# A change to a kernel

A Trainium2 kernel in Tile. Each change is traced through the code before it is run; then its result is given, and at the end why.

## The inputs

From the reference program:

~~~python
D_MODEL = 2048
BATCH = 1
SEQ = 256
DEPTH = 4
N_MIXERS = 3
RMS_EPS = 1e-6
RWKV_HEAD_DIM = 64
RWKV_HEADS = D_MODEL // RWKV_HEAD_DIM
DECAY_LORA = 96
AAA_LORA = 96
MV_LORA = 64
RWKV_LN_EPS = 64e-5
ATT_HEAD_DIM = 128
DILATED_CONFIG = ((128, 1), (512, 4), (2048, 16))
ATT_GROUPS = len(DILATED_CONFIG)
ATT_HEADS_PER_GROUP = D_MODEL // (2 * ATT_HEAD_DIM)
ATT_BRANCH = ATT_HEADS_PER_GROUP * ATT_HEAD_DIM
ATT_QKV = 3 * ATT_GROUPS * ATT_BRANCH
ATT_BLOCK = 128
ROPE_THETA = 500000.0
ROPE_DIM = ATT_HEAD_DIM // 4
POOL_WINDOWS = (2, 4, 8, 16)
POOL_WIDTH = D_MODEL
POOL_GROUP = POOL_WIDTH // len(POOL_WINDOWS)
kernel_name = "hybrid_rwkv7_dilated_attn_pool_trunk"
~~~

The reference program's inputs, by name, type and shape:

~~~text
x: float32 [1, 256, 2048]
positions: int32 [1, 256]
norm_w: float32 [4, 2048]
a_mu: float32 [2, 6, 2048]
a_w_in: float32 [2, 4, 2048, 2048]
a_w0: float32 [2, 2048]
a_w1: float32 [2, 2048, 96]
a_w2: float32 [2, 96, 2048]
a_a0: float32 [2, 2048]
a_a1: float32 [2, 2048, 96]
a_a2: float32 [2, 96, 2048]
a_k_k: float32 [2, 2048]
a_k_a: float32 [2, 2048]
a_r_k: float32 [2, 32, 64]
a_lnx_w: float32 [2, 2048]
a_lnx_b: float32 [2, 2048]
a_v0: float32 [1, 2048]
a_v1: float32 [1, 2048, 64]
a_v2: float32 [1, 64, 2048]
a_w_out: float32 [2, 2048, 2048]
b_w_in: float32 [1, 2048, 10240]
b_qn_w: float32 [1, 3, 128]
b_kn_w: float32 [1, 3, 128]
b_w_out: float32 [1, 1024, 2048]
c_w_in: float32 [1, 2048, 4096]
c_w_grp: float32 [1, 4, 512, 512]
c_scale: float32 [1, 2048]
c_w_out: float32 [1, 2048, 2048]
~~~

## The kernel

This version passes the check below. Parts that the changes do not touch are left out, as marked.

~~~python
import math
from contextlib import ExitStack
import numpy as np
import concourse.bass as bass
import concourse.tile as tile
from concourse import mybir
F32 = mybir.dt.float32
F32R = mybir.dt.float32r
I32 = mybir.dt.int32
AF = mybir.ActivationFunctionType
ALU = mybir.AluOpType
P = 128
D = 2048
S = 256
KT = D // P
NB = 256
RMS_EPS = 1e-6
LN_EPS = 64e-5
C = 64
NC_ = S // C
PRIO_D = 100
HLB = 3
QNB = 512
QHEADS = QNB // 128
# ... lines 25 to 30 left out
GROUPS = 3
DILATIONS = (1, 4, 16)
WINDOWS = (128, 512, 2048)
HEAD = 128
AHEADS = 8
BRANCH = AHEADS * HEAD
ROPE_HALF = 16
POOL_WIN = (2, 4, 8, 16)
VECS = (
# ... lines 40 to 44 left out
VIX = {v: i for i, v in enumerate(VECS)}
# ... lines 46 to 48 left out
for _n, _w in (("ident", 128), ("bd", 128), ("cent", 128), ("smask", 128),
               ("eye16", 256), ("scan", 256), ("rows", 4),
# ... lines 51 to 55 left out
def shape_constants():
# ... lines 57 to 61 left out
    put("ident", np.eye(P))
    blk = (p[:, None] // 64 == p[None, :] // 64).astype(np.float32)
    put("bd", blk)
    put("cent", np.eye(P) - blk / 64.0)
    put("rows", np.stack([p % 32 < 16, p % 32 >= 16, p % 64 < 32, p % 64 >= 32], 1))
# ... lines 67 to 69 left out
    put("eye16", np.broadcast_to(np.eye(16).reshape(1, 256), (P, 256)))
    put("scan", np.broadcast_to((np.arange(S) % C != 0)[None], (P, S)))
    inv = 500000.0 ** (-np.arange(0, 2 * ROPE_HALF, 2, dtype=np.float64) / (2 * ROPE_HALF))
    rc = np.stack([1.0 / np.minimum(np.arange(16) + 1, w) for w in POOL_WIN])
    put("rcnt", np.broadcast_to(rc.reshape(1, -1), (P, 64)))
# ... lines 75 to 77 left out
    for g, (w, d) in enumerate(zip(WINDOWS, DILATIONS)):
        for tt, off, n in ((0, g * 128, 128), (1, 3 * 128 + g * 256, 256)):
            dist = (tt * 128 + q) - k[:, :n]
            ok = (dist >= 0) & (dist <= w) & (dist % d == 0)
            c2[:, off:off + n] = np.where(ok, 0.0, -1e30)
    return c1, c2, np.ascontiguousarray(np.broadcast_to(inv[None], (P, ROPE_HALF)), np.float32)
class Trunk:
    def __init__(self, tc, ins, out, ctx, layers=(0, 1, 2, 3)):
        self.tc, self.nc, self.i, self.out, self.ctx = tc, tc.nc, ins, out, ctx
        self.layers = layers
        self.queue, self.active, self.pre, self.now = [], [], [], 0.0
        nc = self.nc
        pool = lambda name, bufs=1, **k: ctx.enter_context(tc.tile_pool(name=name, bufs=bufs, **k))
        self.cp = pool("cst")
        self.wp = pool("wts")
        self.xp = pool("mix")
        self.mp = pool("small")
        self.ps = pool("psm", space=bass.MemoryType.PSUM)
        self.dp = pool("drm", space=bass.MemoryType.DRAM)
        self.H = None
        self.hid = None
        self.load = 0.0
        self.xd = [self.dp.tile([KT // 2, P, 2, S], F32, name=f"xd{i}") for i in range(3)]
        self.rd = self.dp.tile([KT // 2, P, 2, S], F32, name="rd")
        self.vd = [self.dp.tile([KT // 2, P, 2, S], F32, name=f"vd{i}") for i in range(2)]
        self.yd = self.dp.tile([KT // 2, P, 2, S], F32, name="yd")
        self.zd = [self.dp.tile([KT // 2, P, 2, S], F32, name=f"zd{i}") for i in range(2)]
# ... lines 105 to 113 stand in the diff
        nc.vector.memset(self.ones, 1.0)
        self.eps = self.cp.tile([P, 5], F32, name="eps")
        nc.vector.memset(self.eps[:, 0:1], RMS_EPS)
        nc.vector.memset(self.eps[:, 1:2], LN_EPS)
        nc.vector.memset(self.eps[:, 2:3], 0.5 * LN_SHIFT * math.log(2.0))
        nc.vector.memset(self.eps[:, 3:4], -ZMIN)
        nc.vector.memset(self.eps[:, 4:5], 1e-24 * 2.0 ** LN_SHIFT)
        self.neg24 = self.cp.tile([P, 1], F32, name="neg24")
        nc.vector.memset(self.neg24, -1e-24)
        c1 = self.cp.tile([P, C1W], F32, name="c1")
        nc.sync.dma_start(c1, self.i["c1"])
        self.c1 = c1
# ... lines 126 to 135 stand in the diff
            nc.vector.tensor_scalar(self.omka[:, l * KT:(l + 1) * KT], self.prm[:, o:o + KT],
                                    -1.0, 1.0, op0=ALU.mult, op1=ALU.add)
        self.zb = self.cp.tile([P, 5 * KT], F32, name="zb")
        for q, key in enumerate((("w0", 0), ("a0", 0), ("w0", 1), ("a0", 1), ("v0",))):
            o = ix[key] * KT
            nc.vector.tensor_scalar_add(self.zb[:, q * KT:(q + 1) * KT], self.prm[:, o:o + KT],
                                        -ZMIN)
        self.zbix = {("w0", 0): 0, ("a0", 0): 1, ("w0", 1): 2, ("a0", 1): 3, ("v0",): 4}
    def cst(self, name):
        o, w = C1[name]
        return self.c1[:, o:o + w]
    def col(self, key, j):
        o = VIX[key] * KT + j
        return self.prm[:, o:o + 1]
    def split(self, src):
# ... lines 151 to 153 left out
        nc.scalar.copy(hi, src)
# ... lines 155 to 158 left out
        made = {}
        def xs(k):
            if k // 2 not in made:
                made[k // 2] = make(k // 2 * 2)
            hi, lo = made[k // 2]
            return hi[:, k % 2], lo[:, k % 2]
        return xs
# ... lines 166 to 172 stand in the diff
        nc.scalar.copy(whi, raw)
        nc.vector.tensor_tensor(wlo, raw, whi.bitcast(F32), op=ALU.subtract)
        return whi, wlo
    def tick(self, us):
        self.now += us
        self.load = max(0.0, self.load - us * self.RATE)
        slack = 0.0
        while True:
            if self.queue and self.queue[0][1]() and all(o[1] != "A" for o in self.active):
                self.active.append([self.queue.pop(0)[0], "A", None, self.now])
# ... lines 183 to 185 left out
            due = [it for it in self.active if it[2] is None and it[3] <= self.now + slack]
            due = [it for it in due if self.load < (self.CAPC if it[1] == "C" else self.CAP)]
# ... lines 188 to 190 left out
            it = min(due, key=lambda o: (o[1] != "C", o[3]))
# ... lines 192 to 212 left out
    def linear(self, wv, n_lo, n_hi, xs, consume, kt=KT, rounds=0, wide=False, then=None):
        nc = self.nc
        blocks = list(range(n_lo, n_hi, NB))
        ch, use = [], []
        while blocks:
            cols = blocks[:2 if wide and not use else 1]
            blocks = blocks[len(cols):]
            ch += [(wv, kc, c) for kc in range(kt // 4) for c in cols]
            use += [(cols, kc, not blocks) for kc in range(kt // 4)]
        got, self.pre = self.pre, []
        assert len(got) <= len(ch)
        done = 0
        if then:
            ch += [(then[0], kc, then[1]) for kc in range(self.AHEAD)]
        own = sum(len(c) for c, _, _ in use)
        pss = None
        for n, (cols, kc, final) in enumerate(use):
# ... lines 230 to 236 left out
            for k4 in range(4):
# ... lines 238 to 245 left out
                for ps, (whi, wlo) in zip(pss, ws):
                    for m in range(2):
# ... lines 248 to 250 left out
                        for q, (a, b) in enumerate(prod):
                            nc.tensor.matmul(ps[:, m], a, b,
                                             start=(k == 0 and m == 0 and q == 0),
                                             stop=(k == kt - 1 and q == 2),
                                             skip_group_check=True)
# ... lines 256 to 260 left out
    def linear_tokens(self, wv, blocks, xs, consume, then):
        nc = self.nc
        kper, nb = wv.shape[-2:]
        ch = [(wv, kc, c) for c in blocks for kc in range(KT // kper)]
# ... lines 265 to 286 left out
    def sigmoid(self, out, z, bias=None, scale=1.0):
        nc = self.nc
        nc.scalar.activation(out, z, AF.Relu, scale=scale,
                             bias=self.eps[:out.shape[0], 3:4] if bias is None else bias)
        self.sigmoid_tail(out)
    def square(self, x, first, last, direct=False):
        nc, sp = self.nc, self.sp
        if first:
            self.acc = None
            self.ss = self.ps.tile([P, S], F32, tag="sm", name="ss", bufs=2) if direct else None
            self.ssn = 0
            self.even = False
        sq = sp.tile([P, 2, S], F32, tag="sq", name="sq", bufs=8 if direct else 2)
# ... lines 300 to 304 left out
        def add(t, stop):
            for q in range(2):
                nc.tensor.matmul(self.ss, self.ones, t[:, q], start=self.ssn == 0,
                                 stop=stop and q == 1)
                self.ssn += 1
# ... lines 310 to 315 left out
            self.ss = self.ps.tile([P, S], F32, tag="sm", name="ss", bufs=2)
# ... lines 317 to 324 left out
    def token_scales(self):
        nc = self.nc
        self.rs = self.tp.tile([P, S], F32, tag="rs", name="rs", bufs=1)
        nc.scalar.activation(self.rs, self.ss, AF.Ln, scale=1.0 / D, bias=self.eps[:, 0:1])
        nc.scalar.activation(self.rs, self.rs, AF.Exp, scale=-0.5)
        sc = self.ps.tile([P, 2, 2], F32, tag="sm", name="ssc", bufs=2)
        for tt in range(2):
# ... lines 332 to 343 left out
        nc.scalar.activation(rs, self.ss, AF.Ln, scale=1.0 / D, bias=self.eps[:, 0:1])
        nc.scalar.activation(rs, rs, AF.Exp, scale=-0.5)
# ... lines 346 to 360 left out
            x = self.mp.tile([P, 2, S], F32, tag="io", name="xx", bufs=4)
# ... lines 362 to 370 left out
        self.hid_pool = self.hid.enter_context(self.phase("hid"))
    def stored(self, li):
        def load(k):
            t = self.mp.tile([P, 2, S], F32, tag="io", name="zl", bufs=4)
# ... lines 375 to 377 left out
    def out_proj(self, wv, xs, kt, li):
        nc = self.nc
        last = li == len(self.layers) - 1
        layer = None if last else self.layers[li + 1]
        late = not last and layer % 3 != 0
        xt, xs2 = [], {}
        src = self.i["xT"] if li == 0 else self.xd[li - 1]
        def consume(j, ps):
            xo = self.mp.tile([P, 2, S], F32, tag="io", name="xo", bufs=4)
            nc.sync.dma_start(xo, src[j // 2])
            xn = (self.sp if last or late else self.hid_pool).tile([P, 2, S], F32, tag="xn", name="xn", bufs=KT // 2)
            nc.vector.tensor_tensor(xn, xo, ps, op=ALU.add)
            nc.sync.dma_start((self.out if last else self.xd[li])[j // 2], xn)
            xt.append(xn)
            if not last:
                self.square(xn, j == 0, j == KT - 2)
        def ahead(k):
# ... lines 395 to 398 left out
            for q in range(2):
                w = self.col(("norm", layer), k // 2 * 2 + q)
                nc.scalar.activation(hi[:, q], xt[k // 2][:, q], AF.Copy, scale=w)
# ... lines 402 to 409 left out
        if late:
            w2 = self.i["b_qkv" if layer % 3 == 1 else "c_w_in"][0]
            then = (w2, 0, whole, True)
        self.linear(wv, 0, D, xs, consume, kt=kt, then=then)
# ... lines 414 to 421 left out
    def mix(self, l, m, k):
        nc = self.nc
        t = self.rp.tile([P, 2, S], F32, tag="mt", name="mt", bufs=2)
        if self.H is not None:
            self.hmake(k)
        else:
            h = []
            for q in range(2):
                h.append(self.rp.tile([P, 2, S], F32, tag="hl", name="hl", bufs=HLB))
                nc.sync.dma_start(h[q], self.hd[k // 2, :, q])
        for q in range(2):
            mu = self.col(("mu", l, m), k + q)
            if self.H is None:
# ... lines 435 to 441 stand in the diff
                                               op0=ALU.mult, op1=ALU.add)
        return t
    def mixer_inputs(self, l, m):
        def make(k):
            if self.H is None:
                return self.split(self.mix(l, m, k))
            with self.tc.manual_schedule(engines={mybir.EngineType.DVE}):
# ... lines 449 to 454 left out
    def lora_in(self, l, n, pool, w2, srcs):
# ... lines 456 to 459 left out
        w2[n] = a[w2n][li_]
        wt = pool.tile([P, KT, rank], F32, tag="l1", name="l1", bufs=2)
        nc.scalar.dma_start(wt, a[w1n][li_])
        u = self.ps.tile([P, 2, rank], F32, tag="sm", name="u", bufs=2)
        for k in range(0, KT, 2):
            x = self.mix(l, m, k)
            for q in range(2):
                for tt in range(2):
                    nc.tensor.matmul(u[:, tt], x[:, q, tt * P:(tt + 1) * P], wt[:, k + q],
                                     start=(k + q + tt == 0), stop=(k + q == KT - 1),
                                     skip_group_check=True)
            yield 0.7, 0.4
        t = self.rp.tile([P, 2, rank], F32, tag="mt", name="lt", bufs=2)
        if n == "w":
            self.sigmoid(t, u, scale=2.0)
            nc.vector.tensor_scalar(t, t, 2.0, -1.0, op0=ALU.mult, op1=ALU.add)
        else:
            nc.scalar.copy(t, u)
        yield 0.0, 3.0
        tp = self.ps.tile([P, S], F32, tag="sm", name="ltp", bufs=2)
        for tt in range(2):
            nc.tensor.transpose(tp[:rank, tt * P:(tt + 1) * P], t[:, tt], self.cst("ident"))
        r = self.rp.tile([rank, S], F32, tag="ls" + n, name="ls" + n, bufs=1)
        nc.scalar.copy(r, tp[:rank])
        srcs[n] = r
    def lora_out(self, out, w2, j, src, rank, key):
        nc = self.nc
        wt = self.rp.tile([rank, 2 * P], F32, tag="l2", name="l2", bufs=2)
        nc.scalar.dma_start(wt, w2[:, j * P:(j + 2) * P])
        z = self.ps.tile([P, 2, S], F32, tag="sm", name="z", bufs=2)
        for q in range(2):
            nc.tensor.matmul(z[:, q], wt[:, q * P:(q + 1) * P], src, start=True, stop=True)
        for q in range(2):
            o = self.zbix[key] * KT + j + q
            nc.scalar.activation(out[:, q], z[:, q], AF.Relu, bias=self.zb[:, o:o + 1])
    def sigmoid_tail(self, t):
        nc = self.nc
        nc.scalar.activation(t, t, AF.Exp, scale=-1.0, bias=self.eps[:t.shape[0], 3:4])
        nc.scalar.activation(t, t, AF.Ln, bias=1.0)
        nc.scalar.activation(t, t, AF.Exp, scale=-1.0)
    def drain(self):
        while self.queue or self.active:
            self.tick(0.5)
    def rwkv(self, l, li):
# ... lines 504 to 509 stand in the diff
            def take(j, ps):
                t = io("rvo")
                nc.scalar.copy(t, ps)
                nc.scalar.dma_start(dst[j // 2], t)
                have[m].add(j)
            return take
        take_r, take_k = keep(self.rd, 0), keep(self.kd, 1)
        def take_v(j, ps):
            t = io("rvo")
            if l == 0:
                nc.scalar.copy(t, ps)
            else:
                sg = io("sgv")
                self.lora_out(sg, w2["v"], j, srcs["v"], LORA_V, ("v0",))
                self.sigmoid_tail(sg)
                nc.sync.dma_start(t, self.vd[0][j // 2])
                nc.vector.tensor_tensor(t, t, ps, op=ALU.subtract)
                nc.vector.tensor_tensor(t, t, sg, op=ALU.mult)
                nc.vector.tensor_tensor(t, t, ps, op=ALU.add)
            nc.scalar.dma_start(self.vd[l][j // 2], t)
            def turn():
                vps = self.ps.tile([P, 2, 2, 2, C], F32, tag="ch", name="vps", bufs=2)
                for tt in range(2):
                    for q in range(2):
                        nc.tensor.matmul(vps[:, tt, :, q], t[:, q, tt * P:(tt + 1) * P],
# ... lines 535 to 542 stand in the diff
        def take_g(j, ps):
            s = io("gs")
            self.sigmoid(s, ps)
            nc.vector.tensor_tensor(s, s, ps, op=ALU.mult)
            have[3].add(j)
            if j in have[4]:
                y = io("yl")
                nc.sync.dma_start(y, self.yd[j // 2])
                nc.vector.tensor_tensor(y, y, s, op=ALU.mult)
                nc.sync.dma_start(self.zd[li % 2][j // 2], y)
                have[5].add(j)
            else:
                nc.scalar.dma_start(self.gd[j // 2], s)
        zs = self.stored(li)
        with self.phase(f"lora{l}") as lp:
            xs = self.mixer_inputs(l, 0)
            self.linear(win(0), 0, 2 * NB, xs, take_r, wide=True)
            self.queue += [(self.lora_in(l, n, lp, w2, srcs), lambda: True)
                           for n in (("w", "a") if l == 0 else ("w", "a", "v"))]
            self.queue.append((self.spill(), lambda: True))
            m, lo = self.order[0][:2]
            then = (win(m), lo, self.mixer_inputs(l, m), False)
            self.part(win(0), 2 * NB, D, xs, take_r, 1 if l == 0 else 2, then)
            self.drain()
        self.H = None
# ... lines 568 to 575 stand in the diff
                if n + 1 < len(self.order):
                    m2, lo2 = self.order[n + 1][:2]
                    then = (win(m2), lo2, self.mixer_inputs(l, m2), False)
                else:
                    then = (a["a_w_out"][l], 0,
                            lambda k: zs(k) if k // 2 * 2 in have[5] else None, True)
# ... lines 582 to 602 stand in the diff
        Wi = T("Wi", [P, 2, S], 1)
        for q in range(2):
            nc.vector.tensor_tensor_scan(Wi[:, q], self.cst("scan"), sg[:, q], 0.0,
                                         op0=ALU.mult, op1=ALU.add)
        W = T("W", [P, 2, NC_, C + 1], 1)
        nc.vector.memset(W[:, :, :, 0:1], 1.0)
        nc.scalar.activation(W[:, :, :, 1:], c3(Wi), AF.Exp, scale=-DECAY)
        nc.scalar.activation(Wi, Wi, AF.Exp, scale=DECAY)
        Wc = T("Wc", [P, 2, NC_], FLY)
        nc.vector.tensor_copy(Wc, W[:, :, :, C])
        kk = T("kk", [P, 2, S], 1)
        for q in range(2):
            nc.scalar.activation(kk[:, q], kt[:, q], AF.Square, scale=self.col(("k_k", l), j + q))
        yield 0.0, 5.0
        ssp = self.ps.tile([P, 2, S], F32, tag="sm", name="ssp", bufs=2)
        nc.tensor.matmul(ssp.rearrange("p q t -> p (q t)"), self.cst("bd"),
                         kk.rearrange("p q t -> p (q t)"), start=True, stop=True)
        nrm = sg[:, 0:2]
        nc.scalar.activation(nrm, ssp, AF.Relu, bias=self.neg24)
# ... lines 622 to 830 stand in the diff
        self.cos = pool.tile([P, 2, ROPE_HALF], F32, name="cos")
        self.sin = pool.tile([P, 2, ROPE_HALF], F32, name="sin")
        with self.tc.tile_pool(name="rope", bufs=1) as tp:
            pi = tp.tile([P, 2], I32, name="pi")
            nc.scalar.dma_start(pi, self.i["pos"])
            invf = tp.tile([P, ROPE_HALF], F32, name="invf")
# ... lines 837 to 840 left out
            for tt in range(2):
                nc.vector.tensor_scalar_mul(ang[:, tt], invf, pf[:, tt:tt + 1])
            k = tp.tile([P, 2, ROPE_HALF], F32, name="k")
            big = 1.5 * 2.0 ** 23
            nc.vector.tensor_scalar(k, ang, 1.0 / (2 * math.pi), big, op0=ALU.mult, op1=ALU.add)
            nc.vector.tensor_scalar_add(k, k, -big)
            rest = 2 * math.pi
            for bits in (4, 12, 20, None):
                if bits is None:
# ... lines 850 to 853 left out
                nc.vector.scalar_tensor_tensor(ang, k, -part, ang, op0=ALU.mult, op1=ALU.add)
# ... lines 855 to 858 left out
            nc.vector.tensor_tensor(cosa, cosa, k, op=ALU.add)
# ... lines 860 to 865 left out
    def attention(self, li):
        nc, sp, tc = self.nc, self.sp, self.tc
        T = lambda tag, shape, bufs: sp.tile(shape, F32, tag=tag, name=tag, bufs=bufs)
# ... lines 869 to 876 left out
        for u in range(6):
            for q, (half, tr) in enumerate(((0, self.cos), (1, self.sin),
                                            (0, self.sin), (1, self.cos))):
                w = qkr[:, u, half * ROPE_HALF:(half + 1) * ROPE_HALF]
                nc.vector.tensor_tensor(tab[:, u, q], tr,
                                        w.unsqueeze(1).broadcast_to([P, 2, ROPE_HALF]),
# ... lines 883 to 894 left out
        heads = [2] * (AHEADS // 2)
# ... lines 896 to 900 left out
        def take(i, pss):
# ... lines 902 to 907 left out
            if part == 2:
                for tt in range(2):
                    for n, t in enumerate(tiles):
                        nc.scalar.activation(t[:, tt], pss[tt][:, n * S:(n + 1) * S], AF.Copy,
                                             scale=self.rsc[:, 0, tt:tt + 1])
# ... lines 913 to 921 left out
                    tp = self.ps.tile([P, 2, S], F32, tag="sm", name="tp", bufs=2)
# ... lines 923 to 933 left out
            t, s = (self.mp.tile([P, 2, S], F32, tag="io", name=n, bufs=4) for n in ("gt", "gs"))
# ... lines 935 to 939 left out
            z = self.mp.tile([P, 2, S], F32, tag="io", name="zg", bufs=4)
# ... lines 941 to 949 left out
    def qk_heads(self, part, g, pss, tab):
        nc, sp = self.nc, self.sp
        T = lambda tag, shape, bufs: sp.tile(shape, F32, tag=tag, name=tag, bufs=bufs)
# ... lines 953 to 955 left out
        for tt in range(2):
            sq = T("sq4", [P, QHEADS, HEAD], 2)
# ... lines 958 to 962 left out
        nc.scalar.activation(ss, ss, AF.Exp, scale=-0.5)
        qs = T("qs", [P, 2, QHEADS, HEAD], 2)
        for tt in range(2):
# ... lines 966 to 976 left out
    def attend(self, hd, ho, qkv, mask, oT):
        nc, sp = self.nc, self.sp
        T = lambda tag, shape, bufs: sp.tile(shape, F32, tag=tag, name=tag, bufs=bufs)
        qT, kT, vt = qkv
        scs = []
        for tt in range(2):
            n = P * (tt + 1)
            sc = T("sc", [P, GROUPS * S], 3)
# ... lines 985 to 988 left out
                sp_ = self.ps.tile([P, 512], F32, tag="sm", name="scp", bufs=2)
# ... lines 990 to 999 left out
            st = T("st", [P, 4], 3)
# ... lines 1001 to 1008 left out
        op = self.ps.tile([P, S], F32, tag="ch", name="op", bufs=2)
        for tt in range(2):
            sc, nb = scs[tt], GROUPS * (tt + 1)
# ... lines 1012 to 1014 left out
                tp = self.ps.tile([P, 4, P], F32, tag="sm", name="ptp", bufs=2)
                for b in range(b0, b1):
                    nc.tensor.transpose(tp[:, b - b0], sc[:, b * P:(b + 1) * P], self.cst("ident"))
# ... lines 1018 to 1020 left out
            for b in range(nb):
                g, kb = divmod(b, tt + 1)
# ... lines 1023 to 1027 left out
    def pooling(self, li):
        nc, sp = self.nc, self.sp
        T = lambda tag, shape, bufs: sp.tile(shape, F32, tag=tag, name=tag, bufs=bufs)
# ... lines 1031 to 1063 left out
        for g in range(4):
# ... lines 1065 to 1080 left out
            self.linear(wg, 0, 512, lambda k, g=g: (dhi[:, g * 4 + k], dlo[:, g * 4 + k]),
                        take_y, kt=4)
    def run(self):
# ... lines 1084 to 1098 left out
        for li, layer in enumerate(self.layers):
            kind = layer % 3
            kt = KT
# ... lines 1102 to 1106 left out
            else:
# ... lines 1108 to 1110 left out
                with self.phase(f"l{li}") as self.sp:
                    if kind == 1:
                        zs = self.attention(li)
                        wo, kt = self.i["b_w_out"][0], BRANCH // P
# ... lines 1115 to 1130 left out
_TOKENS = ["b_qkv"]
_PLAIN = ["a_w2", "a_a2", "a_v2"]
def host_layout(inputs):
# ... lines 1134 to 1137 left out
    for n in _BLOCKS + _TOKENS:
        w = g[n]
        nb, k = (QNB, 2) if n in _TOKENS else (NB, 4)
# ... lines 1141 to 1152 left out
    rows = []
# ... lines 1154 to 1186 left out
~~~

## The check

Each version is built for the chip and then run in the instruction-level simulator with its race detector on. The run must end, and the outputs must be finite and agree with the reference within bounds. A version can fail by a data race, a semaphore race, a deadlock, NaN or inf, wrong values, a read of memory that it has not written, or a refusal by the build. The simulator fills memory that was never written with NaN and refuses most reads of bytes that still belong to an earlier tile. Tile gives a tile its slot at its first write; tiles of one tag take their slots in the order in which the code first writes them, while other ready work may be reordered; a deadlock over slots is found when the kernel is built.

## Change 1, to the kernel above

~~~diff
--- before.py
+++ after.py
@@ -105,9 +105,10 @@
         self.hd = self.dp.tile([KT // 2, P, 2, 2, S], F32, name="hd")
         self.kd = self.dp.tile([KT // 2, P, 2, S], F32, name="kd")
         self.gd = self.dp.tile([KT // 2, P, 2, S], F32, name="gd")
-        self.vcd = self.dp.tile([KT // 2, S, 2 * P], F32, name="vcd")
-        self.ntd = [self.dp.tile([C, 2, 8, C], F32, name=f"ntd{i}") for i in range(2)]
-        self.pxd = [self.dp.tile([16, 64, 32], F32, name=f"pxd{i}") for i in range(2)]
+        self.bd_ = self.dp.tile([KT // 2, P, 2, S], F32, name="bd")
+        self.vcd = self.dp.tile([KT // 4, S, 2, 2, 2, C], F32, name="vcd")
+        self.ntd = [self.dp.tile([C, 2, 16, C], F32, name=f"ntd{i}") for i in range(2)]
+        self.pxd = [self.dp.tile([16, P, 32], F32, name=f"pxd{i}") for i in range(2)]
     def constants(self):
         nc = self.nc
         self.ones = self.cp.tile([P, P], F32, name="ones")
@@ -126,10 +127,6 @@
         self.prm = self.cp.tile([P, NV * KT], F32, name="prm")
         nc.sync.dma_start(self.prm, self.i["prm"])
         ix = VIX
-        n0, n1 = ix[("mu", 0, 0)], ix[("mu", 1, 5)] + 1
-        self.omm = self.cp.tile([P, 12 * KT], F32, name="omm")
-        nc.vector.tensor_scalar(self.omm, self.prm[:, n0 * KT:n1 * KT], -1.0, 1.0,
-                                op0=ALU.mult, op1=ALU.add)
         self.omka = self.cp.tile([P, 2 * KT], F32, name="omka")
         for l in range(2):
             o = ix[("k_a", l)] * KT
@@ -166,7 +163,7 @@
     def weights(self, wv, kc, n0):
         nc = self.nc
         k, nb = wv.shape[-2:]
-        raw = self.wp.tile([P, k, nb], F32, tag="raw", name="raw", bufs=4)
+        raw = self.wp.tile([P, k, nb], F32, tag="raw", name="raw", bufs=3)
         nc.sync.dma_start(raw, wv[n0 // nb, kc])
         whi = self.wp.tile([P, k, nb], F32R, tag="whi", name="whi", bufs=3)
         wlo = self.wp.tile([P, k, nb], F32R, tag="wlo", name="wlo", bufs=3)
@@ -435,7 +432,7 @@
                 nc.vector.scalar_tensor_tensor(t[:, q], h[q][:, 1], mu, h[q][:, 0],
                                                op0=ALU.mult, op1=ALU.add)
             else:
-                o = (l * 6 + m) * KT + k + q
+                o = m * KT + k + q
                 nc.scalar.activation(t[:, q], self.H[:, k + q, 1:], AF.Copy,
                                      scale=self.omm[:, o:o + 1])
                 nc.vector.scalar_tensor_tensor(t[:, q], self.H[:, k + q, 0:S], mu, t[:, q],
@@ -504,6 +501,10 @@
         nc = self.nc
         a = self.i
         w2, srcs, have = {}, {}, (set(), set(), set(), set(), set(), set())
+        self.omm = self.hid_pool.tile([P, 6 * KT], F32, name="omm")
+        o = VIX[("mu", l, 0)] * KT
+        nc.vector.tensor_scalar(self.omm, self.prm[:, o:o + 6 * KT], -1.0, 1.0,
+                                op0=ALU.mult, op1=ALU.add)
         win = lambda m: a["a_w_in"][l, m]
         io = lambda name: self.mp.tile([P, 2, S], F32, tag="io", name=name, bufs=4)
         def keep(dst, m):
@@ -535,8 +536,10 @@
                                          self.cst("cent"), start=True, stop=True)
                 vc = io("vc")
                 nc.scalar.copy(vc, vps.rearrange("p t h q v -> p t (h q v)"))
-                nc.scalar.dma_start(
-                    self.vcd[j // 2].rearrange("(t p) c -> p t c", p=P), vc)
+                for tt in range(2):
+                    nc.scalar.dma_start(
+                        self.vcd[j // 4, tt * P:(tt + 1) * P, :, :, j // 2 % 2],
+                        vc[:, tt].rearrange("p (h q v) -> p h q v", h=2, q=2))
                 have[2].add(j)
                 yield 0.9, 0.0
             self.active.append([turn(), "T", None, self.now + (1.0 if l == 0 else 3.0)])
@@ -568,8 +571,11 @@
         self.hid.close()
         takes = (take_r, take_k, take_v, take_g)
         with self.phase(f"scan{l}") as self.sp:
-            self.queue += [(self.heads(l, li, pr, w2, srcs, have),
-                            lambda pr=pr: 2 * pr in have[0] and 2 * pr in have[1])
+            grp = [[] for _ in range(KT // 4)]
+            st = {"chunks": 0, "BK": False, "NT": None, "Y": False}
+            self.queue += [(self.heads(l, li, pr, w2, srcs, have, grp[pr // 2], st),
+                            lambda pr=pr: (2 * pr in have[0] and 2 * pr in have[1]
+                                           and st["chunks"] >= pr // 2 - 1))
                            for pr in range(KT // 2)]
             for n, (m, lo, hi, rounds) in enumerate(self.order):
                 xs = then[2]
@@ -582,21 +588,19 @@
                 self.part(win(m), lo, hi, xs, takes[m], rounds, then)
             self.drain()
         return zs
-    def heads(self, l, li, pr, w2, srcs, have):
+    def heads(self, l, li, pr, w2, srcs, have, grp, st):
         nc, sp = self.nc, self.sp
         dma = nc.sync.dma_start
         T = lambda tag, shape, bufs: sp.tile(shape, F32, tag=tag, name=tag, bufs=bufs)
         c3 = lambda t: t.rearrange("p q (c t) -> p q c t", c=NC_)
         half = (slice(0, 64), slice(64, 128))
-        FLY = 3
+        FLY = 4
         j = 2 * pr
         sg = T("sg", [P, 4, S], 1)
         self.lora_out(sg[:, 0:2], w2["w"], j, srcs["w"], LORA_W, ("w0", l))
         self.lora_out(sg[:, 2:4], w2["a"], j, srcs["a"], LORA_W, ("a0", l))
         kt = T("kt", [P, 2, S], 1)
         dma(kt, self.kd[j // 2])
-        r = T("r", [P, 2, S], 1)
-        dma(r, self.rd[j // 2])
         yield 1.8, 1.5
         self.sigmoid_tail(sg)
         aa = sg[:, 2:4]
@@ -622,209 +626,261 @@
         nc.scalar.activation(nrm, nrm, AF.Ln, scale=float(2.0 ** LN_SHIFT),
                              bias=self.eps[:, 4:5])
         nc.scalar.activation(nrm, nrm, AF.Exp, scale=-0.5, bias=self.eps[:, 2:3])
-        kp = T("kp", [P, 2, S], FLY)
+        kp = T("kp", [P, 2, S], 1)
         for q in range(2):
             nc.vector.scalar_tensor_tensor(kk[:, q], kt[:, q], self.col(("k_k", l), j + q),
                                            nrm[:, q], op0=ALU.mult, op1=ALU.mult)
             nc.scalar.activation(kp[:, q], aa[:, q], AF.Identity,
                                  scale=self.col(("k_a", l), j + q),
                                  bias=self.omka[:, l * KT + j + q:l * KT + j + q + 1])
+        nc.vector.tensor_tensor(kp, kp, kt, op=ALU.mult)
+        nc.vector.tensor_tensor(aa, aa, kk, op=ALU.mult)
         yield 0.9, 3.0
-        nc.vector.tensor_tensor(kp, kp, kt, op=ALU.mult)
+        while st["BK"]:
+            yield 0.0, 1.0
+        st["BK"] = True
+        r = T("kt", [P, 2, S], 1)
+        dma(r, self.rd[j // 2])
         BK = T("BK", [P, 2, NC_, 2, C], 1)
         AR = T("AR", [P, 2, 2, NC_, 2, C], FLY)
         for hh, rows in enumerate(half):
             nc.vector.scalar_tensor_tensor(AR[rows, hh, :, :, 0, :], c3(kk)[rows], -1.0,
                                            W[rows, :, :, 0:C], op0=ALU.mult, op1=ALU.mult)
+        nc.vector.tensor_tensor(BK[:, :, :, 0, :], c3(aa), c3(Wi), op=ALU.mult)
+        nc.vector.tensor_tensor(BK[:, :, :, 1, :], c3(kp), c3(Wi), op=ALU.mult)
+        yield 0.0, 3.0
+        for hh, rows in enumerate(half):
             nc.vector.tensor_tensor(AR[rows, hh, :, :, 1, :], c3(r)[rows], W[rows, :, :, 1:],
                                     op=ALU.mult)
-        nc.vector.tensor_tensor(aa, aa, kk, op=ALU.mult)
-        nc.vector.tensor_tensor(BK[:, :, :, 0, :], c3(aa), c3(Wi), op=ALU.mult)
-        nc.vector.tensor_tensor(BK[:, :, :, 1, :], c3(kp), c3(Wi), op=ALU.mult)
         for q in range(2):
             nc.vector.scalar_tensor_tensor(kp[:, q], r[:, q], self.col(("r_k", l), j + q),
                                            kp[:, q], op0=ALU.mult, op1=ALU.mult)
-        yield 0.0, 5.0
+        dma(self.bd_[j // 2], kp)
+        yield 0.0, 3.0
         yield "S", lambda: True
         mk = self.cst("smask")
-        NT = T("NT", [P, 8, C], 2)
-        MR = T("MR", [64, 2, 2, NC_, C], FLY)
+        if pr % 2 == 0:
+            while st["NT"] is not None:
+                yield 0.0, 1.0
+            st["NT"] = T("NT", [P, 16, C], 1)
+        NT = st["NT"]
+        n0 = pr % 2 * 8
+        MR = T("MR", [P, 2, NC_, C], FLY)
         for q in range(2):
-            scs = [self.ps.tile([P, NC_, 2, C], F32, tag="sm", name="sc", bufs=2) for _ in half]
+            sb, sk = (self.ps.tile([P, NC_, 2, C], F32, tag="sm", name="sc", bufs=2)
+                      for _ in range(2))
             for c in range(NC_):
                 for hh, rows in enumerate(half):
-                    nc.tensor.matmul(scs[hh][:, c], BK[rows, q, c], AR[rows, hh, q, c],
+                    nc.tensor.matmul(sb[rows, c], BK[rows, q, c, 0], AR[rows, hh, q, c],
+                                     start=True, stop=True)
+                for hh, rows in enumerate(half):
+                    nc.tensor.matmul(sk[half[1 - hh], c], BK[rows, q, c, 1], AR[rows, hh, q, c],
                                      start=True, stop=True)
             yield 1.8, 2.0
+            nc.scalar.copy(NT[:, n0 + q * NC_:n0 + (q + 1) * NC_], sb[:, :, 0, :])
+            nc.vector.tensor_tensor(MR[:, q], sb[:, :, 1, :],
+                                    mk[:, C:].unsqueeze(1).broadcast_to([P, NC_, C]),
+                                    op=ALU.mult)
             for hh, rows in enumerate(half):
-                sc = scs[hh]
-                nc.scalar.copy(NT[rows, q * NC_:(q + 1) * NC_], sc[0:64, :, 0, :])
-                nc.vector.tensor_tensor(MR[:, q, hh], sc[0:64, :, 1, :],
-                                        mk[0:64, C:].unsqueeze(1).broadcast_to([64, NC_, C]),
-                                        op=ALU.mult)
+                k = half[1 - hh]
                 nc.vector.tensor_tensor(
-                    AR[half[1 - hh], hh, q].rearrange("p c a t -> p c (a t)"),
-                    sc[64:128].rearrange("p c a t -> p c (a t)"),
-                    mk[64:128].unsqueeze(1).broadcast_to([64, NC_, 2 * C]), op=ALU.mult)
+                    AR[k, hh, q].rearrange("p c a t -> p c (a t)"),
+                    sk[k].rearrange("p c a t -> p c (a t)"),
+                    mk[k].unsqueeze(1).broadcast_to([64, NC_, 2 * C]), op=ALU.mult)
             yield 0.0, 1.0
-        BT = T("BT", [P, 2, NC_, P], FLY)
+        BT = T("BT", [P, 2, 2, NC_, C], FLY)
+        idn = self.cst("ident")
+        tps = [self.ps.tile([P, 2, NC_, C], F32, tag="sm", name="tps", bufs=2) for _ in half]
         for q in range(2):
-            tps = self.ps.tile([P, NC_, P], F32, tag="sm", name="tps", bufs=2)
             for c in range(NC_):
-                nc.tensor.transpose(tps[:, c], BK[:, q, c].rearrange("p b t -> p (b t)"),
-                                    self.cst("ident"))
-            nc.scalar.copy(BT[:, q], tps)
+                for b in range(2):
+                    for hh, rows in enumerate(half):
+                        nc.tensor.matmul(tps[hh][half[hh ^ b], q, c], BK[rows, q, c, b],
+                                         idn[rows, rows], start=True, stop=True)
+        for hh in range(2):
+            nc.scalar.copy(BT[:, hh], tps[hh])
         yield 0.9, 1.0
+        st["BK"] = False
+        grp.append((AR, MR, BT, Wc))
+        if pr % 2:
+            yield from self.group(l, li, pr // 2, have, grp, st)
+    def group(self, l, li, gr, have, grp, st):
+        nc, sp = self.nc, self.sp
+        dma = nc.sync.dma_start
+        T = lambda tag, shape, bufs: sp.tile(shape, F32, tag=tag, name=tag, bufs=bufs)
+        half = (slice(0, 64), slice(64, 128))
+        NT = st["NT"]
         yield "D", lambda: True
-        ntd, pxd = self.ntd[pr % 2], self.pxd[pr % 2]
+        ntd, pxd = self.ntd[gr % 2], self.pxd[gr % 2]
         for hh, rows in enumerate(half):
             dma(ntd[:, hh], NT[rows])
-        Nb = T("Nb", [64, 16, 16], 1)
+        Nb = T("Nb", [P, 16, 16], 1)
         for b in range(4):
             o = 16 * b
-            dma(Nb[16 * b:16 * b + 16],
+            dma(Nb[32 * b:32 * b + 32],
                 ntd[o:o + 16, :, :, o:o + 16].rearrange("i h n t -> (h n) i t"))
-        px = T("px", [64, 16, 2, 16], 1)
-        nc.scalar.copy(px[:, :, 0], self.cst("eye16")[0:64].rearrange("p (i t) -> p i t", i=16))
+        px_ = T("px", [P, 16, 32], 1)
+        px = px_.rearrange("p i (w t) -> p i w t", w=2)
+        nc.scalar.copy(px[:, :, 0], self.cst("eye16").rearrange("p (i t) -> p i t", i=16))
         yield 0.0, 7.0
-        tmp = T("tmp", [64, 64], 1)
+        tmp = T("tmp", [P, 64], 1)
         with self.tc.high_priority(PRIO_D):
             for i in range(15):
                 w = 15 - i
                 t = tmp[:, 0:(i + 1) * w].rearrange("p (a b) -> p a b", b=w)
                 dst = px[:, 0:i + 1, 0, i + 1:]
-                nc.vector.tensor_tensor(t, px[:, 0:i + 1, 0, i:i + 1].broadcast_to([64, i + 1, w]),
-                                        Nb[:, i:i + 1, i + 1:].broadcast_to([64, i + 1, w]),
+                nc.vector.tensor_tensor(t, px[:, 0:i + 1, 0, i:i + 1].broadcast_to([P, i + 1, w]),
+                                        Nb[:, i:i + 1, i + 1:].broadcast_to([P, i + 1, w]),
                                         op=ALU.mult)
                 nc.vector.tensor_tensor(dst, dst, t, op=ALU.add)
         nc.scalar.copy(px[:, :, 1], px[:, :, 0].rearrange("p i t -> p t i"))
-        dma(pxd.rearrange("i p w -> p i w"), px.rearrange("p i w t -> p i (w t)"))
-        pc = T("pc", [P, 16, 16], 1)
+        dma(pxd.rearrange("i p w -> p i w"), px_)
+        pc = T("px", [P, 16, 32], 1).rearrange("p n (w t) -> p (n w) t", w=2)
         for b in range(4):
             for hh in range(2):
                 o = 64 * hh + 16 * b
-                f = 16 * b + 8 * hh
-                dma(pc[o:o + 16], pxd[:, f:f + 8].rearrange("i n (w t) -> i (n w) t", w=2))
+                f = 32 * b + 16 * hh
+                dma(pc[o:o + 16], pxd[:, f:f + 16].rearrange("i n (w t) -> i (n w) t", w=2))
         yield 0.0, 14.0
         rowm = self.cst("rows")
-        PX = T("PX", [P, 8, 2, 32], 1)
+        PX = T("PX", [P, 16, 2, 32], 1)
         for o in range(2):
             nc.scalar.activation(PX[:, :, :, 16 * o:16 * o + 16],
                                  pc.rearrange("p (n w) t -> p n w t", w=2), AF.Copy,
                                  scale=rowm[:, o:o + 1])
         P0, X0 = PX[:, :, 0], PX[:, :, 1]
+        bank = lambda name: self.ps.tile([P, 16, 32], F32, tag="nt", name=name, bufs=2)
         def prod(fa, fb, kk_):
-            q_ = self.ps.tile([P, 8, 32], F32, tag="nt", name="q", bufs=2)
-            for n in range(8):
+            q_ = bank("q")
+            for n in range(16):
                 for o in range(0, P, 32):
                     nc.tensor.matmul(q_[o:o + 32, n], fa(o, n)[o:o + kk_], fb[o:o + kk_, n],
                                      start=True, stop=True)
             return q_
         zp = prod(lambda o, n: NT[:, n, o % 64:o % 64 + 32], X0, 16)
         yield 1.3, 2.0
-        Z = T("Z", [P, 8, 32], 1)
+        Z = T("px", [P, 16, 32], 1)
         nc.scalar.activation(Z, zp, AF.Copy, scale=rowm[:, 1:2])
         xp = prod(lambda o, n: P0[:, n], Z, 32)
         pp = prod(lambda o, n: Z[:, n], P0, 32)
-        yield 2.6, 2.0
+        yield 2.6, 2.5
         nc.vector.tensor_tensor(X0, X0, xp, op=ALU.add)
         nc.vector.tensor_tensor(P0, P0, pp, op=ALU.add)
-        zp = self.ps.tile([P, 8, 32], F32, tag="nt", name="zp", bufs=2)
-        for n in range(8):
+        zp = bank("zp")
+        for n in range(16):
             for b in (0, 64):
                 nc.tensor.matmul(zp[b + 32:b + 64, n], NT[b:b + 32, n, 32:], X0[b:b + 32, n],
                                  start=True, stop=True)
-        yield 0.7, 2.0
-        Z2 = T("Z", [P, 8, 32], 1)
+        st["NT"] = None
+        yield 1.0, 2.0
+        Z2 = T("px", [P, 16, 32], 1)
         for b in (0, 64):
             nc.scalar.copy(Z2[b + 32:b + 64], zp[b + 32:b + 64])
-        pp = self.ps.tile([P, 8, 32], F32, tag="nt", name="pp", bufs=2)
-        for n in range(8):
+        pp = bank("pp")
+        for n in range(16):
             for b in (0, 64):
                 nc.tensor.matmul(pp[b:b + 32, n], Z2[b + 32:b + 64, n], P0[b + 32:b + 64, n],
                                  start=True, stop=True)
-        Pm = T("P", [P, 8, C], 2)
+        yield 1.0, 1.5
+        yield "C", lambda: (4 * gr in have[2] and 4 * gr + 2 in have[2] and not st["Y"])
+        Pm = T("P", [P, 16, C], 1)
         for o in range(2):
             nc.scalar.activation(Pm[:, :, 32 * o:32 * o + 32], P0, AF.Copy,
                                  scale=rowm[:, 2 + o:3 + o])
-        yield 0.7, 1.5
         for b in (0, 64):
             nc.vector.tensor_copy(Pm[b:b + 32, :, 32:], pp[b:b + 32])
-        yield "C", lambda: j in have[2]
-        UV = T("UV", [P, NC_, 2, 2, C], 1)
-        SV = T("SV", [P, NC_, 2, 2, C], 1)
-        vv = self.vcd[j // 2].rearrange("(c p) v -> p c v", p=C)
-        flat = lambda t: t.rearrange("p c q v -> p c (q v)")
-        dma(flat(SV[64:128, :, 0]), vv[:, :, 0:P])
-        dma(flat(SV[0:64, :, 1]), vv[:, :, P:])
-        dma(UV[64:128].rearrange("p c h q v -> p c (h q v)"), vv)
+        vv = self.vcd[gr]
+        flat = lambda t: t.rearrange("p q s v -> p (q s v)")
+        def values(c):
+            SV = T("SV", [P, 2, 2, 2, C], 2)
+            UV = T("UV", [P, 2, 2, 2, C], 2)
+            vc = vv[c * C:(c + 1) * C]
+            for hh, rows in enumerate((half[1], half[0])):
+                for t in (SV, UV):
+                    dma(flat(t[rows, hh]), flat(vc[:, hh]))
+            return SV, UV
+        Y = T("Y", [P, 2, 2, S], 1)
+        each = [(s, q, hh, rows) for s in range(2) for q in range(2)
+                for hh, rows in enumerate(half)]
+        SV, UV = values(0)
         for hh, rows in enumerate(half):
-            nc.vector.memset(SV[rows, 0, hh], 0.0)
-        Y = T("Y", [P, 2, S], 1)
-        each = [(q, hh, rows) for q in range(2) for hh, rows in enumerate(half)]
+            nc.vector.memset(SV[rows, hh], 0.0)
+        bank = lambda name: self.ps.tile([P, 2, 2, C], F32, tag="ch", name=name, bufs=2)
         for c in range(NC_):
-            xps = self.ps.tile([P, 2, C], F32, tag="ch", name="xps", bufs=2)
-            for q, hh, rows in each:
-                nc.tensor.matmul(xps[rows, q], AR[:, hh, q, c, 0, :], SV[:, c, hh, q, :],
+            xps = bank("xps")
+            for s, q, hh, rows in each:
+                nc.tensor.matmul(xps[rows, q, s], grp[s][0][:, hh, q, c, 0, :], SV[:, hh, q, s],
                                  start=True, stop=True)
-            yield 0.44, 1.3
-            X = T("X", [P, 2, C], 2)
+            nxt = values(c + 1) if c < NC_ - 1 else None
+            yield 0.5, 1.3
+            X = T("X", [P, 2, 2, C], 1)
             nc.scalar.copy(X, xps)
-            ups = self.ps.tile([P, 2, C], F32, tag="ch", name="ups", bufs=2)
-            for q, hh, rows in each:
-                nc.tensor.matmul(ups[rows, q], Pm[rows, q * NC_ + c], X[rows, q],
-                                 start=True, stop=True)
-            yield 0.33, 1.3
-            nc.vector.tensor_copy(UV[0:64, c, 0], ups[0:64])
-            nc.scalar.copy(UV[0:64, c, 1], ups[64:128])
-            if c < NC_ - 1:
-                sps = self.ps.tile([P, 2, C], F32, tag="ch", name="sps", bufs=2)
-                for q, hh, rows in each:
-                    nc.tensor.matmul(sps[rows, q], BT[:, q, c, 64 * hh:64 * hh + 64],
-                                     UV[:, c, hh, q, :], start=True, stop=True)
+            ups = bank("ups")
+            for s, q, hh, rows in each:
+                nc.tensor.matmul(ups[rows, q, s], Pm[rows, s * 8 + q * NC_ + c],
+                                 X[rows, q, s], start=True, stop=True)
+            yield 0.4, 1.6
+            nc.vector.tensor_copy(UV[0:64, 0], ups[0:64])
+            nc.scalar.copy(UV[64:128, 1], ups[64:128])
+            if nxt:
+                sps = bank("sps")
+                for s, q, hh, rows in each:
+                    nc.tensor.matmul(sps[rows, q, s], grp[s][2][:, hh, q, c],
+                                     UV[:, hh, q, s], start=True, stop=True)
                 for hh, rows in enumerate(half):
-                    nc.vector.tensor_tensor(SV[rows, c + 1, hh], SV[rows, c, hh], sps[rows],
-                                            op=ALU.add)
-                    nc.vector.tensor_tensor(SV[rows, c + 1, hh], SV[rows, c + 1, hh],
-                                            Wc[rows, :, c:c + 1].broadcast_to([64, 2, C]),
-                                            op=ALU.mult)
-            yps = self.ps.tile([P, 2, C], F32, tag="ch", name="yps", bufs=2)
-            for q, hh, rows in each:
-                nc.tensor.matmul(yps[rows, q], SV[:, c, hh, q, :], AR[:, hh, q, c, 1, :],
-                                 start=(q == 0), stop=False, skip_group_check=True)
-            for q, hh, rows in each:
-                nc.tensor.matmul(yps[rows, q], UV[0:64, c, hh, q, :], MR[:, q, hh, c, :],
+                    S_ = nxt[0][rows, hh]
+                    nc.vector.tensor_tensor(S_, SV[rows, hh], sps[rows], op=ALU.add)
+                    for s in range(2):
+                        nc.vector.tensor_tensor(
+                            S_[:, :, s], S_[:, :, s],
+                            grp[s][3][rows, :, c:c + 1].broadcast_to([64, 2, C]), op=ALU.mult)
+            yps = bank("yps")
+            for s, q, hh, rows in each:
+                nc.tensor.matmul(yps[rows, q, s], SV[:, hh, q, s], grp[s][0][:, hh, q, c, 1, :],
+                                 start=(s == 0 and q == 0), stop=False, skip_group_check=True)
+            for s, q, hh, rows in each:
+                nc.tensor.matmul(yps[rows, q, s], UV[rows, hh, q, s], grp[s][1][rows, q, c],
                                  start=False, stop=True, skip_group_check=True)
-            yield 1.21, 1.3
-            nc.scalar.copy(Y[:, :, c * C:(c + 1) * C], yps)
+            yield 1.6, 1.5
+            st["Y"] = True
+            nc.scalar.copy(Y[:, :, :, c * C:(c + 1) * C], yps)
+            if nxt:
+                SV, UV = nxt
+        st["chunks"] += 1
         yield "E", lambda: True
         fl = lambda t: t.rearrange("p q t -> p (q t)")
-        sq = T("gsq", [P, 2, S], 1)
-        nc.scalar.activation(sq, Y, AF.Square)
-        v = self.mp.tile([P, 2, S], F32, tag="io", name="v", bufs=4)
-        dma(v, self.vd[l][j // 2])
-        gps = self.ps.tile([P, 2, S], F32, tag="ch", name="gps", bufs=2)
-        nc.tensor.matmul(fl(gps), self.cst("bd"), fl(sq), start=True, stop=True)
-        bps = self.ps.tile([P, 2, S], F32, tag="ch", name="bps", bufs=2)
-        nc.tensor.matmul(fl(bps), self.cst("bd"), fl(kp), start=True, stop=True)
-        yield 1.8, 2.5
-        nc.scalar.activation(sq, gps, AF.Ln, scale=1.0 / 64, bias=self.eps[:, 1:2])
-        nc.scalar.activation(sq, sq, AF.Exp, scale=-0.5)
-        nc.vector.tensor_tensor(v, v, bps, op=ALU.mult)
-        for q in range(2):
-            nc.vector.scalar_tensor_tensor(Y[:, q], Y[:, q], self.col(("lnw", l), j + q), sq[:, q],
-                                           op0=ALU.mult, op1=ALU.mult)
-            nc.vector.scalar_tensor_tensor(Y[:, q], v[:, q], self.col(("lnb", l), j + q), Y[:, q],
-                                           op0=ALU.add, op1=ALU.add)
-        have[4].add(j)
-        if j in have[3]:
-            g = self.mp.tile([P, 2, S], F32, tag="io", name="gl", bufs=4)
-            dma(g, self.gd[j // 2])
-            nc.vector.tensor_tensor(Y, Y, g, op=ALU.mult)
-            dma(self.zd[li % 2][j // 2], Y)
-            have[5].add(j)
-        else:
-            dma(self.yd[j // 2], Y)
+        for s in range(2):
+            j = 4 * gr + 2 * s
+            y = Y[:, :, s]
+            sq = T("gsq", [P, 2, S], 1)
+            nc.scalar.activation(sq, y, AF.Square)
+            v, kp = (self.mp.tile([P, 2, S], F32, tag="io", name=n, bufs=4) for n in ("v", "kb"))
+            dma(kp, self.bd_[j // 2])
+            dma(v, self.vd[l][j // 2])
+            gps = self.ps.tile([P, 2, S], F32, tag="ch", name="gps", bufs=2)
+            nc.tensor.matmul(fl(gps), self.cst("bd"), fl(sq), start=True, stop=True)
+            bps = self.ps.tile([P, 2, S], F32, tag="ch", name="bps", bufs=2)
+            nc.tensor.matmul(fl(bps), self.cst("bd"), fl(kp), start=True, stop=True)
+            yield 1.8, 2.5
+            nc.scalar.activation(sq, gps, AF.Ln, scale=1.0 / 64, bias=self.eps[:, 1:2])
+            nc.scalar.activation(sq, sq, AF.Exp, scale=-0.5)
+            nc.vector.tensor_tensor(v, v, bps, op=ALU.mult)
+            for q in range(2):
+                nc.vector.scalar_tensor_tensor(y[:, q], y[:, q], self.col(("lnw", l), j + q),
+                                               sq[:, q], op0=ALU.mult, op1=ALU.mult)
+                nc.vector.scalar_tensor_tensor(y[:, q], v[:, q], self.col(("lnb", l), j + q),
+                                               y[:, q], op0=ALU.add, op1=ALU.add)
+            have[4].add(j)
+            if j in have[3]:
+                g = self.mp.tile([P, 2, S], F32, tag="io", name="gl", bufs=4)
+                dma(g, self.gd[j // 2])
+                nc.vector.tensor_tensor(y, y, g, op=ALU.mult)
+                dma(self.zd[li % 2][j // 2], y)
+                have[5].add(j)
+            else:
+                dma(self.yd[j // 2], y)
+            yield 0.0, 1.5
+        st["Y"] = False
     def rope_tables(self):
         nc = self.nc
         pool = self.cp
~~~

### Trace

1. Hunks in order.
- DRAM: new `bd_`; `vcd` becomes [4,S,2,2,2,C]; `ntd` and `pxd` double.
- `omm` moves to `hid_pool`, 6*KT wide, written per layer, index `m*KT+k+q`.
- `raw` bufs 4 to 3.
- `turn`: two DMAs into `vcd`.
- Queue: `grp`, `st`, gate on `chunks`.
- `heads`: FLY 4, `r` joins tag "kt", `kp` bufs 1 and spilled, `NT` [P,16,C] bufs 1, new "sm" tiles `sb`, `sk`, `tps`, matmuls against `idn[rows, rows]`.
- `group`: "px" tag shared by `px_`, `pc`, `Z`, `Z2`; "nt" tiles [P,16,32]; `SV`/`UV` per chunk; "ch" tiles [P,2,2,C]; `Y` [P,2,2,S].

2. `omm`. Written at the top of `rwkv`, before the first `mixer_inputs`. It is read only while `self.H` is set, and `self.H = None` precedes `self.hid.close()`. The old slice of 12 consecutive `mu` rows fixes the layout, so `o:o+6*KT` covers layer l. Largest index 5*16+15 = 95 < 96. Whether `hid_pool` is open for both rwkv layers depends on lines left out.

3. `raw` is released after the copy to `whi` and the subtract into `wlo`, which both follow its DMA. Three slots form no cycle.

4. Tag "kt", one slot. Does `r` wait on a reader of `kt` placed after it? The last reader, `tensor_tensor(kp, kp, kt)`, was moved above `r = T("kt"...)`. The next pair's `kt` needs `r` released. `tick` admits a new "A" item only when `all(o[1] != "A" ...)`, so only after `yield "S"`, and the reads of `r` and `dma(self.bd_..., kp)` come before that yield. The same gate covers `kp`, `W`, `Wi`, `kk`.

5. `BK`, `NT` and FLY. `st["BK"]` is cleared after the `tps` matmuls, the last readers of `BK`. Pair 1 reads `NT = st["NT"]` in its S stage, and pair 0 set it before clearing `BK`. Pair 2 waits for `st["NT"] = None`, which follows the `zp` matmuls reading `NT[b:b+32, n, 32:]`. Pairs 4 and 5 need `chunks >= 1`, so at most four AR/MR/BT/Wc tiles are open in trace order, equal to FLY.

6. Score matmuls. `sb[rows, c]` takes lhsT `BK[rows,q,c,0]` [64,64] and rhs `AR[rows,hh,q,c]` [64,128], output 64×128. `sb` is 4·2·64·4 = 2048 bytes, one bank. For c=0: hh=0 reads partitions 0–63 and writes `sb` 0–63; hh=1 reads 64–127 and writes `sb` 64–127. `sk` crosses: hh=0 writes 64–127, hh=1 writes 0–63. Is this a row-tile conflict? The old code gave each half its own tile; now two row tiles write one bank back to back. The Trainium skill, PSUM — Partial Sum Buffer, quotes AWS that different row tiles cannot use one bank at once, and reports the measured error for one bank × quadrant. Here the two row tiles own disjoint quadrants in every c and q. The unchanged `prod` has this shape too (row tile o into partitions o:o+32 of one bank), which agrees with the per-quadrant reading. Closed by `sb[rows, c]` and `sk[half[1 - hh], c]`, each binding one row tile to one partition half.

7. `tps`. `tps[hh][half[hh ^ b], q, c]` uses lhsT `BK[rows,q,c,b]` with rows fixed by hh, so each bank has a single row tile. `BT[:,0]` holds B^T on 0–63 and K^T on 64–127; `BT[:,1]` is the reverse. All entries over q, c, b are written. Both "sm" slots are taken only after the readers of `sb`/`sk` are issued.

8. Layout against `UV`. `values` writes `t[half[1],0]` and `t[half[0],1]` with V. `UV[0:64,0]` and `UV[64:128,1]` get U from `ups`. So hh=0 is (U;V) against (B;K) and hh=1 is (V;U) against (K;B): consistent. `AR[:,hh]` holds a/r on its own rows and masked K scores on the other half; `SV[:,hh]` holds state on its own rows (memset at c=0, `S_` afterwards) and V on the other half. `MR[rows]` pairs with `UV[rows,hh]`, the U half. `mk[0:64]` now serves as the full 128-column mask for hh=1, and `mk[64:, C:]` for MR; the `smask` definition is among the lines left out.

9. `vcd`. Dimensions are (group, t, h, q, s, v). The write fixes s = j//2 % 2 from `vc` (h,q,v). The read `vc[:, hh]` is [64,q,s,v], matching `SV[rows,hh]`. The "C" gate needs `4*gr` and `4*gr+2` in `have[2]`, both s values.

10. Inverse stage. `Nb` partition = 32b+16h+n, with n = s·8+q·4+c. `pc` read: f = 32b+16hh, 16 entries × 2 × 16 = [16,32,16], matching `pc[o:o+16]`. `Pm[rows, s*8+q*NC_+c]` matches `n0+q*NC_+c`. The "px" chain: `px_` is last read by the `pxd` DMA, on which `pc` depends anyway; `pc` is read into `PX` before `Z`; `Z` is read by `xp` and `pp` before `Z2`. "nt" runs `zp`, `xp`, `pp`, `zp`, `pp` on two slots, each freed by an earlier reader. A tile is 2048 bytes, still one bank. The final `pp` is held across the "C" yield while the next group's D stage may want `PX` and "nt"; the stage exclusion in `tick` is left out, so this is undecided.

11. `yps`. The first pass has `start` at s=0, q=0 for both halves, clearing each half's quadrants; the other (q,s) columns find clear bits and overwrite. The second pass accumulates. In the old second pass both halves used `UV[0:64]`; now hh=1 uses rows 64–127 into `yps[64:128]`, again on disjoint quadrants, as `ups` already was. `values(c+1)` takes slot two; `values(c+2)` is traced after the `yps` readers of chunk c.

12. `Y`, one slot. `st["Y"]` is set at the first copy and cleared after E, and the next group's "C" waits on it. `y = Y[:,:,s]` is [P,2,S], strided, legal for the activation and the DMAs. `kb` is read after the `bd_` store of the same j. "io" holds `v` across one yield, one of four slots; `take_g` may need two more, and its reads finish within the call.

13. SBUF per partition. Growth in bytes: AR +8192, BT +4096, Y +2048, P +... unchanged at 4096, PX +2048, px +0 net with `pc`, `Z` merged, X 0. Savings: kp −4096, r −2048, MR 12288→8192, raw −4096, omm −768, SV/UV unchanged. The net is near +1.3 KiB; the total cannot be formed.

14. Weighing. No printed line shows a certain fault. The possible ones, in order: the detector treating two row tiles in one bank (`sb`, `sk`, `yps`) as a conflict; a slot cycle on `PX`/"nt" across the "C" yield; SBUF space; the `smask` halves. The riskiest new access is the `sb`/`sk` write, closed by the one-half-per-row-tile output slices. The forecast is a pass.

Verdict before the run: it passes the check (chance of passing: 62 in 100).

### Result

The version passed the check. It also gave the right result on a Trainium2 chip.

## Why change 1 passed

A near version failed with a data race:

~~~text
PsumBankConflict: PSUM bank conflict (core 0): PE WRITE(ups_3418) and the earlier PE WRITE(ups_3418) both use PSUM bank 4, partitions 0-31, and nothing orders them: the earlier instruction is PE instruction #1964 and engine PE is only synchronized with PE instructions through #1953. PSUM collision: two Tensor Engine matmuls from different row tiles (stationary operands at SBUF partitions 0 and 64, tiling mode 64x64) write the same PSUM bank quadrant (partitions 0-63 and 0-63) without ordering. The PE array runs different row tiles of one tiling mode concurrently; on trn2 this is NRT error 1004 (PSUM_COLLISION) at 4 or more fp32 columns per matmul and silently wrong sums at 1-2 columns.
[cut]
~~~

From that version to this one (the hunks that bear on the fault; 3 others are left out):

~~~diff
--- before.py
+++ after.py
@@ -814,13 +818,13 @@
             ups = bank("ups")
             for s, q, hh, rows in each:
-                nc.tensor.matmul(ups[half[q], hh, s], Pm[rows, s * 8 + q * NC_ + c],
+                nc.tensor.matmul(ups[rows, q, s], Pm[rows, s * 8 + q * NC_ + c],
                                  X[rows, q, s], start=True, stop=True)
             yield 0.4, 1.6
-            nc.vector.tensor_copy(UV[0:64, :, 0], ups[0:64])
-            nc.scalar.copy(UV[64:128, :, 1], ups[64:128])
+            nc.vector.tensor_copy(UV[0:64, 0], ups[0:64])
+            nc.scalar.copy(UV[64:128, 1], ups[64:128])
             if nxt:
                 sps = bank("sps")
                 for s, q, hh, rows in each:
-                    nc.tensor.matmul(sps[rows, q, s], grp[s][2][:, q, c, 64 * hh:64 * hh + 64],
+                    nc.tensor.matmul(sps[rows, q, s], grp[s][2][:, hh, q, c],
                                      UV[:, hh, q, s], start=True, stop=True)
                 for hh, rows in enumerate(half):
@@ -836,7 +840,6 @@
                                  start=(s == 0 and q == 0), stop=False, skip_group_check=True)
             for s, q, hh, rows in each:
-                nc.tensor.matmul(yps[rows, q, s], UV[half[q], hh, q, s],
-                                 grp[s][1][half[q], hh, c], start=False, stop=True,
-                                 skip_group_check=True)
+                nc.tensor.matmul(yps[rows, q, s], UV[rows, hh, q, s], grp[s][1][rows, q, c],
+                                 start=False, stop=True, skip_group_check=True)
             yield 1.6, 1.5
             st["Y"] = True
~~~

The exposed place is the `ups` product in `group`. Its tile is [P,2,2,C], 1024 bytes per partition, one bank. Its stationary operand `Pm[rows, ...]` alternates between partitions 0–63 and 64–127 on consecutive matmuls, since `hh` is innermost in `each`.

The message states the rule: two row tiles of one tiling mode must not write the same bank quadrant unordered. The Trainium skill, PSUM — Partial Sum Buffer, reports that case as measured, but also quotes AWS forbidding two row tiles a whole bank at once, which is stricter than the message. This version shares banks on disjoint quadrants; it passed, and was right on the chip.

`ups[rows, q, s]` keeps it right: the output half follows the operand half, as `ups[rows, q]` did in the kernel before the change. The near version wrote `ups[half[q], hh, s]`. At q=0, hh=0 and hh=1 both land on partitions 0–63, matching "stationary operands at SBUF partitions 0 and 64" and "partitions 0-63 and 0-63" on `ups_3418`.

Its second `yps` pass had the same shape: `UV[half[q], hh, q, s]` into `yps[rows, q, s]` sends both row tiles to one half as q changes (likely the next conflict; not run). `UV[rows, hh, q, s]` removes that.

The trace in hindsight. The forecast was right. Step 6 decided it by reading the row-tile rule per quadrant, and step 11 applied that to `yps`. The `ups` write got only a clause there.

False in step 13: "px +0 net". The old `px`, `pc` and `Z` took 2048+1024+1024 bytes and the shared tag takes 2048, so −2048. On the listed items the net is −768 bytes, not "+1.3 KiB". False in step 6: "unchanged `prod`". Its loop went from 8 to 16 and its tile doubled; that support also leaned on passing code.

Steps 2, 8 and 10 rested on left-out lines. The result settles those, the SBUF space and the bank-sharing doubt.

To carry over. When a change packs matmuls whose stationary operands start at different partitions (0 and 64) into one PSUM tile, tabulate operand half against output half over the loop. Each output quadrant of the bank should be written from one row tile only by the matmuls of one tiling mode, unless something orders the writes.
